# MoE chunk loop: rebased starting counts of the handshake semaphores on the tensor, scalar, vector and pool engines

A Trainium2 kernel in raw Bass, reviewed for correctness before it was run.

## The reference

~~~python
import jax, jax.numpy as jnp
from jax import lax
import numpy as np
D_MODEL = 1024
BATCH = 1
SEQ = 256
DEPTH = 2
DEC_BATCH = 8
DEC_SEQ = 1
PAST_LEN = 2048
PAGE_SIZE = 128
N_EVEN = (DEPTH + 1) // 2
N_ODD = DEPTH // 2
GLA_HEADS = 4
GLA_DV = D_MODEL // 2 // GLA_HEADS
GLA_DK = GLA_DV // 2
GLA_KW = GLA_HEADS * GLA_DK
GLA_VW = GLA_HEADS * GLA_DV
GLA_GATE_RANK = 16
GLA_TAU = 16.0
GLA_CHUNK = 16
CONV_CH = D_MODEL // 2
CONV_WIDTH = 31
IN0_SIZES = (GLA_KW, GLA_KW, GLA_VW, GLA_VW, GLA_GATE_RANK, 2 * CONV_CH)
IN0_WIDTH = sum(IN0_SIZES)
MIX0_WIDTH = GLA_VW + CONV_CH
POOL_WINDOWS = (2, 4, 8, 16)
POOL_GROUPS = len(POOL_WINDOWS)
POOL_GC = D_MODEL // POOL_GROUPS
POOL_BUF = max(POOL_WINDOWS) - 1
MOE_GROUPS = 4
MOE_EXPERTS = 4
MOE_TOPK = 2
MOE_FF = 512
ALPHA = (2 * DEPTH) ** 0.25
BETA = (8 * DEPTH) ** -0.25
LN_EPS = 1e-5
kernel_name = "hybrid_gla_conformer_pool_hmoe_step"
def _standardize(x):
    xf = x.astype(jnp.float32)
    mu = jnp.mean(xf, -1, keepdims=True)
    var = jnp.mean(jnp.square(xf - mu), -1, keepdims=True)
    return ((xf - mu) * lax.rsqrt(var + LN_EPS)).astype(x.dtype)
def layer_norm(x, gain, bias):
    return _standardize(x) * gain + bias
def ada_mod(c, w, b):
    m = jax.nn.silu(c) @ w + b
    shift, scale, gate = jnp.split(m, 3, axis=-1)
    return shift[:, None], scale[:, None], gate[:, None]
def gla_recurrence(q, k, v, log_a, s0):
    B, L = q.shape[:2]
    C = min(GLA_CHUNK, L)
    pad = (-L) % C
    f32 = jnp.float32
    q, k, v, log_a = (t.astype(f32) for t in (q, k, v, log_a))
    if pad:
        pw = ((0, 0), (0, pad), (0, 0), (0, 0))
        q, k, v, log_a = (jnp.pad(t, pw) for t in (q, k, v, log_a))
    n = (L + pad) // C
    def to_chunks(t):
        return t.reshape(B, n, C, GLA_HEADS, t.shape[-1]).transpose(1, 0, 3, 2, 4)
    mask = jnp.tril(jnp.ones((C, C), dtype=bool))[:, :, None]
    def step(s, inp):
        qc, kc, vc, ac = inp
        b = jnp.cumsum(ac, axis=2)
        o_inter = jnp.einsum('bhck,bhkv->bhcv', qc * jnp.exp(b), s)
        diff = b[:, :, :, None, :] - b[:, :, None, :, :]
        dec = jnp.where(mask, jnp.exp(jnp.where(mask, diff, 0.0)), 0.0)
        att = jnp.einsum('bhtk,bhsk,bhtsk->bhts', qc, kc, dec)
        o_intra = jnp.einsum('bhts,bhsv->bhtv', att, vc)
        b_last = b[:, :, -1]
        s_new = jnp.exp(b_last)[..., None] * s + jnp.einsum(
            'bhsk,bhsv->bhkv', kc * jnp.exp(b_last[:, :, None] - b), vc)
        return s_new, o_inter + o_intra
    s_fin, o = lax.scan(step, s0.astype(f32),
                        (to_chunks(q), to_chunks(k), to_chunks(v), to_chunks(log_a)))
    o = o.transpose(1, 0, 3, 2, 4).reshape(B, n * C, GLA_HEADS, GLA_DV)[:, :L]
    return o, s_fin.astype(s0.dtype)
def mixer_even(h, s_gla, conv_buf, w_in, w_a2, b_a, gla_norm_g, conv_w, conv_b,
               conv_ln_g, conv_ln_b, w_out):
    B, L, _ = h.shape
    z = h @ w_in
    q, k, v, g, a_lr, u = jnp.split(z, np.cumsum(IN0_SIZES)[:-1].tolist(), axis=-1)
    q = q.reshape(B, L, GLA_HEADS, GLA_DK) * (GLA_DK ** -0.5)
    k = k.reshape(B, L, GLA_HEADS, GLA_DK)
    v = v.reshape(B, L, GLA_HEADS, GLA_DV)
    log_a = jax.nn.log_sigmoid((a_lr @ w_a2 + b_a).astype(jnp.float32)) / GLA_TAU
    log_a = log_a.reshape(B, L, GLA_HEADS, GLA_DK)
    o, s_new = gla_recurrence(q, k, v, log_a, s_gla)
    o = _standardize(o.astype(h.dtype)).reshape(B, L, GLA_VW) * gla_norm_g
    o = o * jax.nn.silu(g)
    ua, ug = jnp.split(u, 2, axis=-1)
    glu = ua * jax.nn.sigmoid(ug)
    full = jnp.concatenate([conv_buf.astype(glu.dtype), glu], axis=1)
    y = lax.conv_general_dilated(full, conv_w[:, None, :].astype(full.dtype), window_strides=(1,),
                                 padding='VALID', dimension_numbers=('NWC', 'WIO', 'NWC'),
                                 feature_group_count=CONV_CH) + conv_b
    y = jax.nn.silu(layer_norm(y, conv_ln_g, conv_ln_b))
    new_buf = full[:, -(CONV_WIDTH - 1):]
    return jnp.concatenate([o, y], axis=-1) @ w_out, s_new, new_buf
def mixer_odd(h, pool_buf, start_pos, w_grp, pool_scale, w_out):
    B, L, D = h.shape
    full = jnp.concatenate([pool_buf.astype(h.dtype), h], axis=1)
    cs = jnp.cumsum(full.astype(jnp.float32), axis=1)
    cs = jnp.concatenate([jnp.zeros((B, 1, D), jnp.float32), cs], axis=1)
    end = cs[:, POOL_BUF + 1:]
    pos = start_pos + jnp.arange(L)
    outs = []
    for gi, w in enumerate(POOL_WINDOWS):
        sl = slice(gi * POOL_GC, (gi + 1) * POOL_GC)
        start = cs[:, POOL_BUF + 1 - w: POOL_BUF + 1 - w + L, sl]
        cnt = jnp.minimum(w, pos + 1).astype(jnp.float32)[None, :, None]
        outs.append((end[..., sl] - start) / cnt)
    pooled = jnp.concatenate(outs, axis=-1).astype(h.dtype) - h
    mixed = jnp.einsum('blgc,gcd->blgd', pooled.reshape(B, L, POOL_GROUPS, POOL_GC), w_grp)
    mixed = mixed.reshape(B, L, D) * pool_scale
    return mixed @ w_out, full[:, -POOL_BUF:]
def hier_moe(h, w_coarse, b_coarse, w_fine, b_fine, w_gate, w_up, w_down):
    B, L, D = h.shape
    t = h.reshape(-1, D)
    pc = jax.nn.softmax((t @ w_coarse + b_coarse).astype(jnp.float32), axis=-1)
    pg, gidx = lax.top_k(pc, 1)
    fine_logits = jnp.einsum('td,gde->tge', t, w_fine) + b_fine
    fine_sel = jnp.take_along_axis(fine_logits, gidx[:, :, None], axis=1)[:, 0]
    pf = jax.nn.softmax(fine_sel.astype(jnp.float32), axis=-1)
    vals, eidx = lax.top_k(pf, MOE_TOPK)
    wts = pg * (vals / jnp.sum(vals, -1, keepdims=True))
    fine_w = jnp.sum(jax.nn.one_hot(eidx, MOE_EXPERTS) * wts[..., None], axis=1)
    comb = (jax.nn.one_hot(gidx[:, 0], MOE_GROUPS)[:, :, None] * fine_w[:, None, :]).astype(t.dtype)
    out = jnp.zeros_like(t)
    for g in range(MOE_GROUPS):
        hid = jax.nn.silu(jnp.einsum('td,edf->tef', t, w_gate[g])) * jnp.einsum('td,edf->tef', t, w_up[g])
        out = out + jnp.einsum('tef,efd->td', hid * comb[:, g, :, None], w_down[g])
    return out.reshape(B, L, D)
def trunk(x, c, s_gla, s_conv, s_pool, start_pos, p):
    new_gla, new_conv, new_pool = [], [], []
    for layer in range(DEPTH):
        i = layer // 2
        shift, scale, gate = ada_mod(c, p['w_ada'][layer, 0], p['b_ada'][layer, 0])
        h = x * (1 + scale) + shift
        if layer % 2 == 0:
            m, sg, sc = mixer_even(h, s_gla[i], s_conv[i], p['w_in_even'][i], p['w_a2'][i], p['b_a'][i],
                                   p['gla_norm_g'][i], p['conv_w'][i], p['conv_b'][i], p['conv_ln_g'][i],
                                   p['conv_ln_b'][i], p['w_out_even'][i])
            new_gla.append(sg)
            new_conv.append(sc)
        else:
            m, sp = mixer_odd(h, s_pool[i], start_pos, p['w_grp_pool'][i], p['pool_scale'][i],
                              p['w_out_odd'][i])
            new_pool.append(sp)
        x = layer_norm(ALPHA * x + (1 + gate) * m, p['ln_g'][layer, 0], p['ln_b'][layer, 0])
        shift, scale, gate = ada_mod(c, p['w_ada'][layer, 1], p['b_ada'][layer, 1])
        h = x * (1 + scale) + shift
        m = hier_moe(h, p['w_coarse'][layer], p['b_coarse'][layer], p['w_fine'][layer], p['b_fine'][layer],
                     p['w_gate'][layer], p['w_up'][layer], p['w_down'][layer])
        x = layer_norm(ALPHA * x + (1 + gate) * m, p['ln_g'][layer, 1], p['ln_b'][layer, 1])
    return x, jnp.stack(new_gla), jnp.stack(new_conv), jnp.stack(new_pool)
def setup_inputs(seed: int = 0) -> dict:
    key = jax.random.key(seed)
    ks = iter(jax.random.split(key, 40))
    nrm = lambda shape, s: jax.random.normal(next(ks), shape, jnp.float32) * s
    D = D_MODEL
    return {
        "x_prompt": nrm((BATCH, SEQ, D), 1.0),
        "x_sample": nrm((DEC_BATCH, DEC_SEQ, D), 1.0),
        "state_gla": nrm((N_EVEN, DEC_BATCH, GLA_HEADS, GLA_DK, GLA_DV), 1.0),
        "state_conv": nrm((N_EVEN, DEC_BATCH, CONV_WIDTH - 1, CONV_CH), 0.5),
        "state_pool": nrm((N_ODD, DEC_BATCH, POOL_BUF, D), 1.0),
        "c_prompt": nrm((BATCH, D), 1.0),
        "c_sample": nrm((DEC_BATCH, D), 1.0),
        "w_ada": nrm((DEPTH, 2, D, 3 * D), 0.2 * D ** -0.5),
        "b_ada": nrm((DEPTH, 2, 3 * D), 0.02),
        "ln_g": 1.0 + nrm((DEPTH, 2, D), 0.02),
        "ln_b": nrm((DEPTH, 2, D), 0.02),
        "w_in_even": nrm((N_EVEN, D, IN0_WIDTH), D ** -0.5),
        "w_a2": nrm((N_EVEN, GLA_GATE_RANK, GLA_KW), GLA_GATE_RANK ** -0.5),
        "b_a": nrm((N_EVEN, GLA_KW), 0.1),
        "gla_norm_g": 1.0 + nrm((N_EVEN, GLA_VW), 0.02),
        "conv_w": nrm((N_EVEN, CONV_WIDTH, CONV_CH), CONV_WIDTH ** -0.5),
        "conv_b": nrm((N_EVEN, CONV_CH), 0.02),
        "conv_ln_g": 1.0 + nrm((N_EVEN, CONV_CH), 0.02),
        "conv_ln_b": nrm((N_EVEN, CONV_CH), 0.02),
        "w_out_even": nrm((N_EVEN, MIX0_WIDTH, D), BETA * MIX0_WIDTH ** -0.5),
        "w_grp_pool": nrm((N_ODD, POOL_GROUPS, POOL_GC, POOL_GC), POOL_GC ** -0.5),
        "pool_scale": 1.0 + nrm((N_ODD, D), 0.1),
        "w_out_odd": nrm((N_ODD, D, D), BETA * D ** -0.5),
        "w_coarse": nrm((DEPTH, D, MOE_GROUPS), D ** -0.5),
        "b_coarse": nrm((DEPTH, MOE_GROUPS), 0.01),
        "w_fine": nrm((DEPTH, MOE_GROUPS, D, MOE_EXPERTS), D ** -0.5),
        "b_fine": nrm((DEPTH, MOE_GROUPS, MOE_EXPERTS), 0.01),
        "w_gate": nrm((DEPTH, MOE_GROUPS, MOE_EXPERTS, D, MOE_FF), D ** -0.5),
        "w_up": nrm((DEPTH, MOE_GROUPS, MOE_EXPERTS, D, MOE_FF), D ** -0.5),
        "w_down": nrm((DEPTH, MOE_GROUPS, MOE_EXPERTS, MOE_FF, D), BETA * MOE_FF ** -0.5),
    }
def reference(x_prompt, x_sample, state_gla, state_conv, state_pool, c_prompt, c_sample,
              w_ada, b_ada, ln_g, ln_b, w_in_even, w_a2, b_a, gla_norm_g, conv_w, conv_b,
              conv_ln_g, conv_ln_b, w_out_even, w_grp_pool, pool_scale, w_out_odd,
              w_coarse, b_coarse, w_fine, b_fine, w_gate, w_up, w_down):
    p = dict(w_ada=w_ada, b_ada=b_ada, ln_g=ln_g, ln_b=ln_b, w_in_even=w_in_even, w_a2=w_a2, b_a=b_a,
             gla_norm_g=gla_norm_g, conv_w=conv_w, conv_b=conv_b, conv_ln_g=conv_ln_g,
             conv_ln_b=conv_ln_b, w_out_even=w_out_even, w_grp_pool=w_grp_pool, pool_scale=pool_scale,
             w_out_odd=w_out_odd, w_coarse=w_coarse, b_coarse=b_coarse, w_fine=w_fine, b_fine=b_fine,
             w_gate=w_gate, w_up=w_up, w_down=w_down)
    z_gla = jnp.zeros((N_EVEN, BATCH) + state_gla.shape[2:], state_gla.dtype)
    z_conv = jnp.zeros((N_EVEN, BATCH) + state_conv.shape[2:], state_conv.dtype)
    z_pool = jnp.zeros((N_ODD, BATCH) + state_pool.shape[2:], state_pool.dtype)
    y_prompt, g_p, cv_p, pl_p = trunk(x_prompt, c_prompt, z_gla, z_conv, z_pool, 0, p)
    y_sample, g_s, cv_s, pl_s = trunk(x_sample, c_sample, state_gla, state_conv, state_pool, PAST_LEN, p)
    return (y_prompt, y_sample, g_p, cv_p, pl_p, g_s, cv_s, pl_s)
_drawn_inputs = setup_inputs
def setup_inputs(seed=0):
    import zlib
    import numpy as np
    out = dict(_drawn_inputs(seed))
    spreads = {}
    factors = {'gla_norm_g': 91.664,
     'conv_b': 7.001,
     'conv_ln_g': 82.606,
     'conv_ln_b': 84.382,
     'b_coarse': 8.0,
     'b_fine': 24.025}
    for name, (base, spread) in spreads.items():
        noise = np.random.default_rng([zlib.crc32(name.encode()), seed]).standard_normal(out[name].shape)
        drawn = base * np.exp(spread * noise) if base else spread * noise
        out[name] = __import__('jax').numpy.asarray(drawn.astype(out[name].dtype))
    for name, factor in factors.items():
        out[name] = (out[name] * factor).astype(out[name].dtype)
    return out
~~~

## The kernel before

This version passed the check below.

Parts that the change does not touch are left out, as marked.

~~~python
from contextlib import ExitStack
import numpy as np
import concourse.bass as bass
from concourse import mybir
F32 = mybir.dt.float32
I32 = mybir.dt.int32
ALU = mybir.AluOpType
ACT = mybir.ActivationFunctionType
AX_X = mybir.AxisListType.X
P = 128
D = 1024
KD = D // P
SEQ = 256
NS = 8
T = SEQ + NS
TT = 3
HEADS, DK, DV = 4, 64, 128
TAPS = 31
HIST = TAPS - 1
CC = 4
PBUF = 15
WINDOWS = (2, 4, 8, 16)
EXPERTS = 16
FF = 512
KF = FF // P
C = 64
MAXCH = EXPERTS + (2 * T) // C + 1
ALPHA = (2 * 2) ** 0.25
EPS = 1e-5
TAU = 16.0
LEVELS = 7
NONE = 8192.0
FAR = 1e30
ADA_UNITS = 6
V_LNG, V_LNB, V_BA, V_GN, V_CB, V_CLG, V_CLB, V_PS, V_CW = 96, 128, 160, 162, 166, 170, 174, 178, 186
V_ALL = V_CW + TAPS * CC
K_ID, K_ONE, K_TRI = 0, 128, 256
K_MASK = 384
K_IOTA = K_MASK + 8 * 128
K_RCNT = K_IOTA + C
K_SELB = K_RCNT + 4 * SEQ
K_SELP = K_SELB + NS * C
K_SELC = K_SELP + 4 * NS
K_VALID = K_SELC + 2 * NS
K_DESC = K_VALID + TT
K_ALL = K_DESC + 4
U_ADA = [0, 11, 17, 25]
U_IN = 6
U_OE = 23
U_PRE = 31
RING = 6
U_OO = U_PRE + 3 * 16
MOE_BASE = [U_PRE, U_OO + 2]
def shape_constants():
# ... lines 55 to 76 left out
    k[:, K_DESC:K_DESC + 4] = np.arange(4, 0, -1)
    return k
class Steps:
    def __init__(self, eng, sem):
        self.eng, self.sem, self.value, self.done = eng, sem, {}, []
    def __call__(self, ins, signal=None):
# ... lines 83 to 85 left out
        self.done.append((s, self.value[s.name]))
        return ins
    def sync(self, back=0):
        if len(self.done) > back:
            self.eng.wait_ge(*self.done[-1 - back])
def build(nc, I, O):
    with ExitStack() as ctx:
        def sb(name, shape, dt=F32):
            return ctx.enter_context(nc.sbuf_tensor(name, shape, dt))
        def sem(name):
            return ctx.enter_context(nc.semaphore(name))
# ... lines 97 to 102 left out
        t2 = sb("t2", [P, KD, T])
        acc = sb("acc", [P, KD, T])
        htm = sb("htm", [P, TT, D])
        stat = sb("stat", [P, T])
# ... lines 107 to 112 left out
        def part(cols, restart=None):
# ... lines 114 to 117 left out
            assert used[0] <= 9984, used[0]
            return work[:, a:a + cols]
        q_ = part(2 * T, 0).rearrange("p (a t) -> p a t", t=T)
        k_ = part(2 * T).rearrange("p (a t) -> p a t", t=T)
# ... lines 122 to 127 left out
        bcum = part(2 * SEQ)
        hf, t1f, t2f, af = (b[:, :, :].rearrange("p k t -> p (k t)") for b in (h, t1, t2, acc))
        dE = t1f[:, 0:4 * SEQ]
        qt = hf[:, 0:4 * SEQ].rearrange("p (a t) -> p a t", a=2)
# ... lines 132 to 147 left out
        PW = 16 + SEQ
# ... lines 149 to 158 left out
        sig = part(KF * C).rearrange("p (k n) -> p k n", k=KF)
        hid = part(KF * C).rearrange("p (k n) -> p k n", k=KF)
        ysb = part(KD * C).rearrange("p (k n) -> p k n", k=KD)
        ytm = part(D)
        sct = part(T)
        lg = part(TT * 20).rearrange("p (t n) -> p t n", t=TT)
        mask = part(TT * EXPERTS).rearrange("p (t n) -> p t n", t=TT)
# ... lines 166 to 186 left out
        bank = [ctx.enter_context(nc.psum_tensor(f"bank{i}", [P, 512], F32)) for i in range(8)]
        ADA = bank[7]
# ... lines 189 to 195 left out
        def E(name):
            if name not in ev:
                ev[name] = sem(name)
            return ev[name]
        def unit_free(eng, u):
            if u >= U_OO:
# ... lines 202 to 206 left out
            else:
                s = max(i for i in range(4) if U_ADA[i] <= u)
                eng.wait_ge(E("ada_units"), ADA_UNITS * s + u - U_ADA[s] + 1)
        def unit_ready(pe, u):
            pe.wait_ge(unit_in[u % RING], 16 * (u // RING + 1))
        def slot(u, m):
            return ring[:, u % RING, :].rearrange("p (k n) -> p k n", k=m)
        def bcast(ap, shape):
            return ap.broadcast_to(shape)
        w_in = I["w_in_even"][0]
        zcols = {"q": 0, "k": 256, "v": 512, "g": 1024, "alr": 1536, "ua": 1552, "ug": 2064}
        def ksplit(ap):
            return ap.rearrange("(k p) n -> p k n", p=P)
        stream = []
        for s in (0, ):
# ... lines 222 to 228 left out
        M = [{n: sem(f"{n}{l}") for n in (
            "table_ready", "hot_ready", "sel_ready", "hot_weighted", "selw_ready", "gather_done", "selwt_done",
            "gateup_done", "down_done", "yt_done", "scatter_products", "hg_copied", "sig_done", "t_done",
            "hid_done", "y_copied", "yt_copied_a", "yt_copied_d", "sct_copied", "scatter_adds", "zeroed",
            "slots_moved")} for l in range(2)]
        VEC_ROWS = []
# ... lines 235 to 241 left out
        N_ROWS, N_SMALL, N_ROUTE, N_HIST = len(VEC_ROWS), 8, 14, 2
        Z_TILES = ([("alr", 0)] + [("qk", n) for n in range(4)] + [("la", n) for n in range(2)]
                   + [(nm, n) for nm in ("ug", "ua", "v", "g") for n in range(4)])
        Z_BY = ["d" if nm in ("la", "ua") else "a" for nm, _ in Z_TILES]
        Z_COUNT = {w: Z_BY.count(w) for w in "ad"}
# ... lines 247 to 250 left out
        def _(sp):
# ... lines 252 to 259 left out
            def expert_unit(l, i, e1):
                name = ("w_gate", "w_up", "w_down")[i]
                w = I[name][l].rearrange("g e d f -> (g e) d f")[e1]
                if not isinstance(e1, int):
                    w = w.rearrange("a d f -> (a d) f")
                return w.rearrange("(k p) n -> p k n", p=P)
            def fill_first_two(l, free):
                for n in range(RING):
# ... lines 268 to 271 left out
            def fill_rest(l):
                sp.wait_ge(M[l]["table_ready"], 1)
                with sp.Fori(1, EXPERTS // 2) as ep:
                    for j in range(2):
                        e = sp.snap(2 * ep + j)
                        chunks = sp.value_load(tab[l][0:1, bass.ds(e - 1, 1)], min_val=1, max_val=MAXCH)
                        for i in range(3):
# ... lines 279 to 299 left out
        def _(pe):
# ... lines 301 to 323 left out
                pe.wait_ge(E("ln_sq"), idx + 1)
                column_sums("ln_var", [t2[:, k, :] for k in range(KD)], bank[1][:, 0:T])
            def token_major(use, src):
                pe.wait_ge(E("tm_src"), use + 1)
                for t in range(TT):
                    n = min(P, T - t * P)
                    for hf in range(2):
                        b = bank[2 * t + hf]
                        for m in range(4):
                            last = tr(b[0:n, P * m:P * (m + 1)], src[:, 4 * hf + m, t * P:t * P + n], ident)
                        last.then_inc(E("tm_tr"), 1)
            def routing(l):
                for t in range(TT):
                    n = min(P, T - t * P)
                    o = bank[6][0:n, 20 * t:20 * t + 20]
                    for k in range(KD):
                        mm(o, h[:, k, t * P:t * P + n], wr[:, l, k, :], start=(k == 0), stop=False)
                    last = mm(o, ones[0:1, 0:n], br[0:1, l, :], start=False, stop=True)
                last.then_inc(E("route_logits"), 1)
            def ranks(l):
                pe.wait_ge(E("route_mask"), l + 1)
                for t in range(TT + 1):
                    o = bank[7][:, EXPERTS * t:EXPERTS * (t + 1)]
                    n = min(t + 1, TT)
                    for i in range(n):
                        last = mm(o, tri if i == t else ones, mask[:, i, :], start=(i == 0), stop=(i == n - 1))
                last.then_inc(E("route_ranks"), 1)
            def moe(l):
                m = M[l]
                G, GU, Y, YT, ST, SC = bank[0], bank[1], bank[2], (bank[3], bank[4]), bank[5], (bank[6], bank[7])
                def gather(outputs=None):
                    for f in range(KD):
                        if f == KD - 1 and outputs is not None:
                            pe.wait_ge(m["y_copied"], outputs)
                        for t in range(TT):
                            last = mm(G[:, C * f:C * (f + 1)], htm[:, t, P * f:P * (f + 1)], sel[:, t, :],
                                      start=(t == 0), stop=(t == TT - 1))
                    last.then_inc(m["gather_done"], 1)
                def scatter(g, adds):
                    pe.wait_ge(m["yt_copied_a"], g)
                    pe.wait_ge(m["yt_copied_d"], g)
                    pe.wait_ge(m["sct_copied"], g)
                    for f in range(KD):
                        pe.wait_ge(m["scatter_adds"], adds[f])
                        mm(SC[f % 2][:, 0:T], ytm[0:C, P * f:P * (f + 1)], sct[0:C, :],
                           start=True, stop=True).then_inc(m["scatter_products"], 1)
                def adds_before(g):
                    return [pe.snap(g * KD + max(f - 1, 0)) for f in range(KD)]
                pe.wait_ge(E("tm_a"), TT * (l + 1))
                pe.wait_ge(E("tm_d"), TT * (l + 1))
                pe.wait_ge(m["zeroed"], 1)
                pe.wait_ge(m["table_ready"], 1)
                pe.wait_ge(m["sel_ready"], 1)
                gather()
                with pe.Fori(0, EXPERTS // 2) as ep:
                    for j in range(2):
                        u = MOE_BASE[l] + 3 * j
                        lo = pe.value_load(tab[l][0:1, bass.ds(2 * ep + j, 1)], min_val=0, max_val=MAXCH)
                        hi = pe.value_load(tab[l][0:1, bass.ds(2 * ep + j + 1, 1)], min_val=1, max_val=MAXCH)
                        filled = [pe.snap((ep + ((u + i) // RING + 1)) * 16) for i in range(3)]
                        wg, wu, wd = slot(u, KD), slot(u + 1, KD), slot(u + 2, KF)
                        with pe.Fori(lo, hi) as g:
                            g1 = pe.snap(g + 1)
                            g2 = pe.snap(g + 2)
                            adds = adds_before(g)
                            pe.wait_ge(m["hg_copied"], g1)
                            pe.wait_ge(m["hid_done"], g)
                            for i, w in enumerate((wg, wu)):
                                pe.wait_ge(unit_in[(u + i) % RING], filled[i])
                                for f in range(KF):
                                    c0 = C * (KF * i + f)
                                    for k in range(KD):
                                        last = mm(GU[:, c0:c0 + C], w[:, k, P * f:P * (f + 1)], hg[:, k, :],
                                                  start=(k == 0), stop=(k == KD - 1))
                            last.then_inc(m["gateup_done"], 1)
                            pe.wait_ge(m["selw_ready"], g1)
                            scatter(g, adds)
                            for t in range(TT):
                                n = min(P, T - t * P)
                                last = tr(ST[0:C, t * P:t * P + n], selw[0:n, t, :], ident[0:n, 0:n])
                            last.then_inc(m["selwt_done"], 1)
                            pe.wait_ge(m["hid_done"], g1)
                            pe.wait_ge(m["y_copied"], g)
                            pe.wait_ge(unit_in[(u + 2) % RING], filled[2])
                            for f in range(KD):
                                for k in range(KF):
                                    last = mm(Y[:, C * f:C * (f + 1)], wd[:, k, P * f:P * (f + 1)], hid[:, k, :],
                                              start=(k == 0), stop=(k == KF - 1))
                            last.then_inc(m["down_done"], 1)
                            pe.wait_ge(m["sel_ready"], g2)
                            gather(g1)
                            for f in range(KD):
                                last = tr(YT[f // 4][0:C, P * (f % 4):P * (f % 4 + 1)], ysb[:, f, :], ident)
                            last.then_inc(m["yt_done"], 1)
                total = pe.value_load(tab[l][0:1, EXPERTS:EXPERTS + 1], min_val=EXPERTS, max_val=MAXCH)
                end = pe.snap(total + 1)
                adds = adds_before(total)
                pe.wait_ge(m["hg_copied"], end)
                scatter(total, adds)
            pe.wait_ge(s_con, 16)
            pe.wait_ge(s_rows, 16 * N_ROWS)
            for i, n in enumerate((96, 90, 124)):
                o = (0, 96, 186)[i]
                last = tr(bank[6][:, o:o + n], rowsA[0:n, i, :], ident[0:n, 0:n])
            last.then_inc(E("vec_tr"), 1)
            pe.wait_ge(E("silu_c"), 1)
            for k in range(KD):
                last = tr(bank[5][:, 9 * k:9 * k + 9], cs[0:9, 0, P * k:P * (k + 1)], ident[0:9, 0:9])
            last.then_inc(E("c_tr"), 1)
            pe.wait_ge(s_x, 32)
            for k in range(KD):
                if k >= 4:
                    pe.wait_ge(E("x_copied"), k - 3)
                for t in range(TT):
                    n = min(P, T - t * P)
                    last = tr(bank[k % 4][:, t * P:t * P + n], htm[0:n, t, P * k:P * (k + 1)], ident[0:n, 0:n])
                last.then_inc(E("x_tr"), 1)
            for n in range(ADA_UNITS):
                ada_unit(0, n)
            pe.wait_ge(E("h0_ready"), 1)
            for i, (name, n) in enumerate(Z_TILES):
                o = bank[i % 6]
                if i >= 6:
                    z_free(pe, i - 6)
                else:
                    pe.wait_ge(E("x_copied"), KD)
                    pe.wait_ge(E("cT_ready"), 1)
                if name == "alr":
                    pe.wait_ge(s_small, 16 * N_SMALL)
                    for k in range(KD):
                        last = mm(o[0:16, 0:T], walr[:, k, :], h[:, k, :], start=(k == 0), stop=(k == KD - 1))
                elif name == "la":
                    z_free(pe, 0)
                    last = mm(o[:, 0:T], wa2[0:16, P * n:P * (n + 1)], alr[0:16, :], start=True, stop=True)
                else:
                    u = U_IN + ("qk", "ug", "ua", "v", "g").index(name)
                    if n == 0:
# ... lines 461 to 549 left out
            OW = 4 * T // 3
# ... lines 551 to 572 left out
            pe.wait_ge(E("out0_src"), 1)
            projection("out0", U_OE, acc)
            for n in range(3):
                ada_unit(3, n)
# ... lines 577 to 619 left out
        def _(act):
            fn = nc.scalar.activation
            A = Steps(act, act_n)
            def copy(dst, src, signal=None, scale=1.0):
                return A(fn(dst, src, ACT.Copy, scale=scale), signal)
            act.dma_start(htm[:, 0:2, :], I["x_prompt"][0].rearrange("(t p) d -> p t d", p=P)).then_inc(s_x, 16)
            act.wait_ge(E("htm_zeroed"), 1)
# ... lines 627 to 688 left out
            OW = 4 * T // 3
            for i in range(3):
                A(fn(sq_flat[:, OW * i:OW * (i + 1)], bank[i][:, 0:OW], ACT.Sqrt, scale=1.0 / DV, bias=epsb[:, 0:1]),
                  E("on_std"))
            act.wait_ge(E("cn_var"), 1)
            A(fn(stat[:, :], bank[4][:, 0:T], ACT.Sqrt, scale=1.0 / FF, bias=epsb[:, 0:1]), E("cn_std"))
            act.wait_ge(E("cn_hat"), 1)
            for c in range(CC):
                A(fn(t2[:, 4 + c, :], t1[:, 4 + c, :], ACT.Sigmoid, scale=vec[:, V_CLG + c:V_CLG + c + 1],
                     bias=vec[:, V_CLB + c:V_CLB + c + 1]), E("cn_sig"))
            def layer_norm(idx):
                act.wait_ge(E("ln_c"), idx + 1)
                A(fn(t2[:, :, :], t1[:, :, :], ACT.Square), E("ln_sq"))
                act.wait_ge(E("ln_var"), idx + 1)
                A(fn(stat[:, :], bank[1][:, 0:T], ACT.Sqrt, scale=1.0 / D, bias=epsb[:, 0:1]), E("ln_std"))
            def token_major(use, dst):
                for t in range(TT):
                    n = min(P, T - t * P)
                    act.wait_ge(E("tm_tr"), 6 * use + 2 * t + 1)
                    copy(dst[0:n, t, 0:512], bank[2 * t][0:n, :], E("tm_a"))
            def routing(l):
                act.wait_ge(E("route_logits"), l + 1)
                act.wait_ge(E("logits_zeroed"), l + 1)
                for t in range(TT):
                    n = min(P, T - t * P)
                    copy(lg[0:n, t, :], bank[6][0:n, 20 * t:20 * t + 20])
                A.sync()
                copy(cnt[:, 0:1], con[:, 0:1], E("route_lg"))
                act.wait_ge(E("route_d1"), l + 1)
                A(fn(small[1], small[0], ACT.Exp), E("route_e1"))
                act.wait_ge(E("route_d2"), l + 1)
                A(fn(small[6], small[5], ACT.Exp), E("route_e2"))
            def moe(l):
                m = M[l]
                G, GU, Y, YT = bank[0], bank[1], bank[2], bank[3]
                flat = lambda ap: ap.rearrange("p k n -> p (k n)")
                act.wait_ge(m["table_ready"], 1)
                total = act.value_load(tab[l][0:1, EXPERTS:EXPERTS + 1], min_val=EXPERTS, max_val=MAXCH)
                act.wait_ge(m["gather_done"], 1)
                fn(flat(hg), G[:, :], ACT.Copy).then_inc(m["hg_copied"], 1)
                with act.Fori(0, total) as g:
                    g1, g2 = act.snap(g + 1), act.snap(g + 2)
                    act.wait_ge(m["gateup_done"], g1)
                    fn(flat(sig), GU[:, 0:KF * C], ACT.Sigmoid).then_inc(m["sig_done"], 1)
                    act.wait_ge(m["down_done"], g1)
                    fn(flat(ysb), Y[:, :], ACT.Copy).then_inc(m["y_copied"], 1)
                    act.wait_ge(m["gather_done"], g2)
                    fn(flat(hg), G[:, :], ACT.Copy).then_inc(m["hg_copied"], 1)
                    act.wait_ge(m["yt_done"], g1)
                    fn(ytm[0:C, 0:512], YT[0:C, :], ACT.Copy).then_inc(m["yt_copied_a"], 1)
            layer_norm(0)
            act.wait_ge(E("mix0_stored"), 1)
            routing(0)
            token_major(0, htm)
            moe(0)
            layer_norm(1)
            act.wait_ge(E("pool_rows_tr"), 1)
            for i in range(2):
                copy(prow[0:PBUF + NS, 512 * i:512 * (i + 1)], bank[4 + i][0:PBUF + NS, :], E("prow_copied"))
            for m in range(KD):
                act.wait_ge(E("grp_done"), m + 1)
                A(fn(t2[:, m, :], bank[m % 4][:, 0:T], ACT.Identity, scale=vec[:, V_PS + m:V_PS + m + 1]),
                  E("grp_copied"))
            layer_norm(2)
            routing(1)
            token_major(1, htm)
            moe(1)
            layer_norm(3)
            token_major(2, outb)
        @block.vector
        def _(dve):
            v = nc.vector
            S = Steps(dve, dve_n)
            def tt(out, a, b, op, signal=None):
                return S(v.tensor_tensor(out, a, b, op), signal)
            def ts(out, a, s1, s2, op0, op1, signal=None):
                return S(v.tensor_scalar(out, a, s1, s2, op0, op1), signal)
            def stt(out, a, s, b, op0, op1, signal=None):
                return S(v.scalar_tensor_tensor(out=out, in0=a, scalar=s, in1=b, op0=op0, op1=op1), signal)
            def one_op(out, a, s1, op, signal=None):
                return S(v.tensor_scalar(out, a, s1, None, op), signal)
            S(v.memset(htm[:, 2, :], 0.0), E("htm_zeroed"))
            S(v.memset(onef[:, :], 1.0))
            S(v.memset(epsb[:, :], EPS), E("small_consts"))
            S(v.memset(glu[:, :, 0:HIST], 0.0))
# ... lines 774 to 817 left out
            for i, (name, n) in enumerate(Z_TILES):
# ... lines 819 to 821 left out
                if name == "la":
                    one_op(la[:, n, :], bank[i % 6][:, 0:T], vec[:, V_BA + n:V_BA + n + 1], ALU.add, E("z_copied_d"))
                    if n == 1:
                        S.sync()
                        one_op(la2, la, -1.0, ALU.mult)
                        S.sync()
                        tt(la2, la2, la, ALU.max, E("la_abs"))
                else:
                    dve.wait_ge(E("z_copied_a"), Z_BY[:Z_TILES.index(("ug", n)) + 1].count("a"))
# ... lines 831 to 839 left out
            def tap(j, c):
                return vec[:, V_CW + j * CC + c:V_CW + j * CC + c + 1]
            S.sync()
            for c in range(CC):
# ... lines 844 to 921 left out
            OW = 4 * T // 3
# ... lines 923 to 943 left out
            S.sync()
            tt(acc[:, 0:4, :], t1[:, 0:4, :], g_, ALU.mult)
            dve.wait_ge(E("cn_std"), 1)
            S(v.reciprocal(stat[:, :], stat[:, :]))
# ... lines 948 to 950 left out
            for c in range(CC):
                ts(acc[:, 4 + c, :], t1[:, 4 + c, :], vec[:, V_CLG + c:V_CLG + c + 1],
                   vec[:, V_CLB + c:V_CLB + c + 1], ALU.mult, ALU.add)
            dve.wait_ge(E("cn_sig"), CC)
            S.sync()
            tt(acc[:, 4:8, :], acc[:, 4:8, :], t2[:, 4:8, :], ALU.mult, E("out0_src"))
            def projected(name, s):
                for m in range(KD):
# ... lines 959 to 971 left out
            def first_of(out, eq, top):
                S.sync()
                tt(eq, eq, con[:, K_DESC:K_DESC + 4].unsqueeze(1).broadcast_to([P, TT, 4]), ALU.mult)
                S.sync()
                S(v.tensor_reduce(top, eq, AX_X, ALU.max))
                S.sync()
                tt(out, eq, top.broadcast_to([P, TT, 4]), ALU.is_equal)
            def routing(l):
# ... lines 980 to 982 left out
                dve.wait_ge(E("route_lg"), l + 1)
                S(v.tensor_reduce(mx, lg[:, :, 0:4], AX_X, ALU.max))
                S.sync()
                tt(d1, lg[:, :, 0:4], wide(mx), ALU.subtract, E("route_d1"))
# ... lines 987 to 997 left out
                S.sync()
                S(v.tensor_reduce(m1, fs, AX_X, ALU.max))
                S.sync()
                tt(d2, fs, wide(m1), ALU.subtract, E("route_d2"))
# ... lines 1002 to 1006 left out
                S.sync()
                S(v.tensor_reduce(m2, f2, AX_X, ALU.max))
                S.sync()
                tt(eq, f2, wide(m2), ALU.is_equal)
# ... lines 1011 to 1047 left out
                for j in range(2, (T + C - 1) // C):
                    S.sync()
                    stt(nch, cnt, float(C * j), nch, ALU.is_gt, ALU.add)
                S.sync()
                S(v.tensor_tensor_scan(incl, onef[:, :], nch, 0.0, ALU.mult, ALU.add))
                S.sync()
                S(v.memset(tabf[:, 0:1], 0.0))
                S(v.tensor_copy(tabf[:, 1:EXPERTS + 1], incl))
                S.sync()
                S(v.tensor_copy(tab[l][:, :], tabf), M[l]["table_ready"])
                tt(cnt, incl, nch, ALU.subtract)
                S.sync()
                one_op(cnt, cnt, float(C), ALU.mult)
                S.sync()
                tt(rank, rank, cnt.unsqueeze(1).broadcast_to([P, TT, EXPERTS]), ALU.add)
                S.sync()
                gs = gslot.rearrange("p (i t) -> p i t", i=2)
                for i in range(2):
                    tt((prod, prod2)[i], rank, pick[i], ALU.mult)
                S.sync()
                for i in range(2):
                    S(v.tensor_reduce(gs[:, i, :], (prod, prod2)[i], AX_X, ALU.add))
                S.sync()
            def moe(l):
                m = M[l]
                GU, YT, ST, SC = bank[1], bank[4], bank[5], (bank[6], bank[7])
                flat = lambda ap: ap.rearrange("p k n -> p (k n)")
                gs = gslot.rearrange("p (i t) -> p i t", i=2)
                def hot_rows():
                    for i in range(2):
                        last = v.tensor_tensor(hot[i], iota.unsqueeze(1).broadcast_to([P, TT, C]),
                                               gs[:, i, :].unsqueeze(2).broadcast_to([P, TT, C]), ALU.is_equal)
                    last.then_inc(m["hot_ready"], 1)
                def move_slots():
                    v.tensor_scalar(gslot, gslot, -float(C), None, ALU.add).then_inc(m["slots_moved"], 1)
                def add(f):
                    return v.tensor_tensor(acc[:, f, :], acc[:, f, :], SC[f % 2][:, 0:T], ALU.add)\
                        .then_inc(m["scatter_adds"], 1)
                S(v.memset(acc[:, :, :], 0.0))
                S(v.memset(ytm, 0.0))
                S(v.memset(sct, 0.0), m["zeroed"])
                hot_rows()
                dve.wait_ge(m["hot_ready"], 1)
                move_slots()
                total = dve.value_load(tab[l][0:1, EXPERTS:EXPERTS + 1], min_val=EXPERTS, max_val=MAXCH)
                S.sync()
                with dve.Fori(0, total) as g:
                    g1, g2 = dve.snap(g + 1), dve.snap(g + 2)
                    g8 = [dve.snap(g * KD + f) for f in range(KD + 1)]
                    dve.wait_ge(m["sig_done"], g1)
                    v.tensor_tensor(flat(sig), flat(sig), GU[:, 0:KF * C], ALU.mult).then_inc(m["t_done"], 1)
                    dve.wait_ge(m["t_done"], g1)
                    v.tensor_tensor(flat(hid), flat(sig), GU[:, KF * C:2 * KF * C], ALU.mult)\
                        .then_inc(m["hid_done"], 1)
                    dve.wait_ge(m["selw_ready"], g1)
                    dve.wait_ge(m["slots_moved"], g1)
                    hot_rows()
                    dve.wait_ge(m["hot_ready"], g2)
                    move_slots()
                    dve.wait_ge(m["scatter_adds"], g8[0])
                    for f in range(KD):
                        dve.wait_ge(m["scatter_products"], g8[f + 1])
                        add(f)
                    dve.wait_ge(m["selwt_done"], g1)
                    v.tensor_copy(sct[0:C, :], ST[0:C, 0:T]).then_inc(m["sct_copied"], 1)
                    dve.wait_ge(m["yt_done"], g1)
                    v.tensor_copy(ytm[0:C, 512:1024], YT[0:C, :]).then_inc(m["yt_copied_d"], 1)
                t8 = [dve.snap(total * KD + f) for f in range(KD + 1)]
                end = dve.snap(total + 1)
                dve.wait_ge(m["selw_ready"], end)
                dve.wait_ge(m["hg_copied"], end)
                dve.wait_ge(m["scatter_adds"], t8[0])
                for f in range(KD):
                    dve.wait_ge(m["scatter_products"], t8[f + 1])
                    add(f)
                dve.wait_ge(m["scatter_adds"], t8[8])
            def moe_and_residual(l):
                moe(l)
                for f in range(KD):
                    residual(2 * l + 1, f, acc[:, f, :])
                residual_samples(E("ln_r"))
            dve.wait_ge(E("mix0_stored"), 1)
            S(v.memset(lg[:, 2, :], 0.0), E("logits_zeroed"))
            routing(0)
            token_major(0, htm)
            moe_and_residual(0)
            layer_norm(1)
            modulate(2, E("pool_src"))
            S(v.memset(pa[:, :, 0:16], 0.0))
            S(v.memset(pb[:, :, 0:16], 0.0))
            S(v.tensor_copy(pa[:, :, 16:PW], h[:, :, 0:SEQ]))
            src, dst = pa, pb
            for i in range(4):
                S.sync()
                w = 2 ** i
                tt(dst[:, 2 * i:KD, 16:PW], src[:, 2 * i:KD, 16:PW], src[:, 2 * i:KD, 16 - w:PW - w], ALU.add)
                src, dst = dst, src
            S.sync()
            for g in range(4):
                ws = (pb, pa)[g % 2][:, 2 * g:2 * g + 2, 16:PW]
                rc = con[:, K_RCNT + SEQ * g:K_RCNT + SEQ * (g + 1)].unsqueeze(1).broadcast_to([P, 2, SEQ])
                tt(ws, ws, rc, ALU.mult)
            S.sync()
            for g in range(4):
                ws = (pb, pa)[g % 2][:, 2 * g:2 * g + 2, 16:PW]
                tt(t1[:, 2 * g:2 * g + 2, 0:SEQ], ws, h[:, 2 * g:2 * g + 2, 0:SEQ], ALU.subtract)
            dve.wait_ge(E("pool_hist_done"), 1)
            tt(psmp, h[:, :, SEQ:T], bank[6][:, 0:KD * NS].rearrange("p (k b) -> p k b", k=KD), ALU.add)
            S.sync()
            for g, w in enumerate(WINDOWS):
                stt(t1[:, 2 * g:2 * g + 2, SEQ:T], psmp[:, 2 * g:2 * g + 2, :], 1.0 / w, h[:, 2 * g:2 * g + 2, SEQ:T],
                    ALU.mult, ALU.subtract, E("pooled") if g == 3 else None)
            projected("out1", 2)
            layer_norm(2)
# ... lines 1162 to 1171 left out
        def _(pool):
# ... lines 1173 to 1187 left out
            for l in range(2):
                pool.dma_start(wr[:, l, :, 0:4], I["w_coarse"][l].rearrange("(k p) n -> p k n", p=P))\
                    .then_inc(s_mix1, 16)
                for g in range(4):
                    pool.dma_start(wr[:, l, :, 4 + 4 * g:8 + 4 * g],
                                   I["w_fine"][l, g].rearrange("(k p) n -> p k n", p=P)).then_inc(s_mix1, 16)
                pool.dma_start(br[0:1, l, 0:4], I["b_coarse"][l:l + 1, :]).then_inc(s_mix1, 16)
                pool.dma_start(br[0:1, l, 4:20], I["b_fine"][l:l + 1].rearrange("l g e -> l (g e)"))\
                    .then_inc(s_mix1, 16)
            store(O[6][0, :, 0:HIST - 1, :], I["state_conv"][0, :, 1:HIST, :])
            store(O[7][0, :, 0:PBUF - 1, :], I["state_pool"][0, :, 1:PBUF, :])
            pool.wait_ge(E("x_copied"), KD)
            st4 = state.rearrange("p b (a n) -> p b a n", a=2)
            for a in range(2):
                pool.dma_start(st4[:, :, a, :], I["state_gla"][0, :, 2 * a:2 * a + 2].rearrange("b h k v -> (h k) b v"))\
                    .then_inc(s_state, 16)
            pool.wait_ge(E("gfin_copied"), 1)
            for a in range(2):
                store(O[2][0, 0, 2 * a:2 * a + 2].rearrange("h k v -> (h k) v"), gfin[:, a, :])
            pool.wait_ge(E("state_new"), 1)
            for a in range(2):
                store(O[5][0, :, 2 * a:2 * a + 2].rearrange("b h k v -> (h k) b v"), st4[:, :, a, :])
            pool.wait_ge(E("conv_rows_copied"), 1)
            store(O[3][0, 0], conv_rows[0:HIST, :])
            store(O[6][0, :, HIST - 1, :], conv_rows[HIST:HIST + NS, :])
            pool.wait_ge(s_out, 16 * stores[0])
            pool.nop().then_inc(E("mix0_stored"), 1)
            def moe(l):
                m = M[l]
                flat = lambda ap: ap.rearrange("p k n -> p (k n)")
                w = wsel.rearrange("p (i t) -> p i t", i=2)
                pool.wait_ge(m["table_ready"], 1)
                total = pool.value_load(tab[l][0:1, EXPERTS:EXPERTS + 1], min_val=EXPERTS, max_val=MAXCH)
                end = pool.snap(total + 1)
                with pool.Fori(0, end) as g:
                    g1 = pool.snap(g + 1)
                    w1, w2 = pool.snap(g * 2 + 1), pool.snap(g * 2 + 2)
                    pool.wait_ge(m["hot_ready"], g1)
                    pool.wait_ge(m["gather_done"], g)
                    v.tensor_tensor(flat(sel), flat(hot[0]), flat(hot[1]), ALU.add).then_inc(m["sel_ready"], 1)
                    pool.wait_ge(m["sel_ready"], g1)
                    for i in range(2):
                        v.tensor_tensor(hot[i], hot[i], w[:, i, :].unsqueeze(2).broadcast_to([P, TT, C]), ALU.mult)\
                            .then_inc(m["hot_weighted"], 1)
                    pool.wait_ge(m["hot_weighted"], w2)
                    pool.wait_ge(m["selwt_done"], g)
                    v.tensor_tensor(flat(selw), flat(hot[0]), flat(hot[1]), ALU.add).then_inc(m["selw_ready"], 1)
            moe(0)
            pool.wait_ge(E("ln_r"), 2)
            pool.dma_start(wgrp, I["w_grp_pool"][0].rearrange("g (c p) n -> p g c n", p=P)).then_inc(s_hist, 16)
            pool.dma_start(pbuf[0:NS * PBUF, :], I["state_pool"][0].rearrange("b j d -> (b j) d")).then_inc(s_hist, 16)
            pool.wait_ge(E("prow_copied"), 2)
            store(O[4][0, 0], prow[0:PBUF, :])
            store(O[7][0, :, PBUF - 1, :], prow[PBUF:PBUF + NS, :])
            moe(1)
            for t in range(TT):
                pool.wait_ge(E("tm_a"), 2 * TT + t + 1)
                pool.wait_ge(E("tm_d"), 2 * TT + t + 1)
                if t < 2:
                    store(O[0][0, P * t:P * (t + 1), :], outb[:, t, :])
                else:
                    store(O[1][:, 0, :], outb[0:NS, t, :])
            pool.wait_ge(s_out, 16 * stores[0])
_INS = ["x_prompt", "x_sample", "state_gla", "state_conv", "state_pool", "c_prompt", "c_sample", "w_ada", "b_ada",
        "ln_g", "ln_b", "w_in_even", "w_a2", "b_a", "gla_norm_g", "conv_w", "conv_b", "conv_ln_g", "conv_ln_b",
        "w_out_even", "w_grp_pool", "pool_scale", "w_out_odd", "w_coarse", "b_coarse", "w_fine", "b_fine",
        "w_gate", "w_up", "w_down"]
_OUTS = [(1, SEQ, D), (NS, 1, D), (1, 1, HEADS, DK, DV), (1, 1, HIST, FF), (1, 1, PBUF, D),
         (1, NS, HEADS, DK, DV), (1, NS, HIST, FF), (1, NS, PBUF, D)]
def kernel(**inputs):
    import concourse.bacc as bacc
    from concourse.bass_utils import run_bass_kernel_spmd as run
    nc = bacc.Bacc("TRN2", target_bir_lowering=False, num_devices=1)
    arrays, ins = {}, {}
    for name in _INS:
        arrays["in_" + name] = np.ascontiguousarray(inputs[name])
    arrays["in_shape_constants"] = shape_constants()
    for name, a in arrays.items():
        ins[name[3:]] = nc.dram_tensor(name, a.shape, mybir.dt.from_np(a.dtype), kind="ExternalInput").ap()
    outs = [nc.dram_tensor(f"out_{i}", s, F32, kind="ExternalOutput").ap() for i, s in enumerate(_OUTS)]
    build(nc, ins, outs)
    r = run(nc, [arrays], core_ids=[0])
    return tuple(r.results[0][f"out_{i}"] for i in range(len(_OUTS)))
~~~

## The change

The expert loop had waits whose first trip asked for zero, with the initial state covered separately by one `zeroed` signal. The change gives each such semaphore an explicit starting credit. The credit is either the memset that prepares the buffer (`acc`, `hid`, `sct`, `ytm[:, 512:1024]`) or a `sem_inc` from the engine that owns the count. Every matching wait moves up by that credit, so first and later trips follow the same rule with positive targets.

~~~diff
--- before.py
+++ after.py
@@ -358,20 +358,22 @@
                         for t in range(TT):
                             last = mm(G[:, C * f:C * (f + 1)], htm[:, t, P * f:P * (f + 1)], sel[:, t, :],
                                       start=(t == 0), stop=(t == TT - 1))
                     last.then_inc(m["gather_done"], 1)
-                def scatter(g, adds):
-                    pe.wait_ge(m["yt_copied_a"], g)
-                    pe.wait_ge(m["yt_copied_d"], g)
-                    pe.wait_ge(m["sct_copied"], g)
+                def scatter(g1, adds):
+                    pe.wait_ge(m["yt_copied_a"], g1)
+                    pe.wait_ge(m["yt_copied_d"], g1)
+                    pe.wait_ge(m["sct_copied"], g1)
                     for f in range(KD):
                         pe.wait_ge(m["scatter_adds"], adds[f])
                         mm(SC[f % 2][:, 0:T], ytm[0:C, P * f:P * (f + 1)], sct[0:C, :],
                            start=True, stop=True).then_inc(m["scatter_products"], 1)
                 def adds_before(g):
-                    return [pe.snap(g * KD + max(f - 1, 0)) for f in range(KD)]
+                    return [pe.snap((g + 1) * KD + max(f - 1, 0)) for f in range(KD)]
                 pe.wait_ge(E("tm_a"), TT * (l + 1))
                 pe.wait_ge(E("tm_d"), TT * (l + 1))
+                pe.sem_inc(m["gather_done"], 1)
+                pe.sem_inc(m["selwt_done"], 1)
                 pe.wait_ge(m["zeroed"], 1)
                 pe.wait_ge(m["table_ready"], 1)
                 pe.wait_ge(m["sel_ready"], 1)
                 gather()
@@ -386,9 +388,9 @@
                             g1 = pe.snap(g + 1)
                             g2 = pe.snap(g + 2)
                             adds = adds_before(g)
                             pe.wait_ge(m["hg_copied"], g1)
-                            pe.wait_ge(m["hid_done"], g)
+                            pe.wait_ge(m["hid_done"], g1)
                             for i, w in enumerate((wg, wu)):
                                 pe.wait_ge(unit_in[(u + i) % RING], filled[i])
                                 for f in range(KF):
                                     c0 = C * (KF * i + f)
@@ -396,31 +398,31 @@
                                         last = mm(GU[:, c0:c0 + C], w[:, k, P * f:P * (f + 1)], hg[:, k, :],
                                                   start=(k == 0), stop=(k == KD - 1))
                             last.then_inc(m["gateup_done"], 1)
                             pe.wait_ge(m["selw_ready"], g1)
-                            scatter(g, adds)
+                            scatter(g1, adds)
                             for t in range(TT):
                                 n = min(P, T - t * P)
                                 last = tr(ST[0:C, t * P:t * P + n], selw[0:n, t, :], ident[0:n, 0:n])
                             last.then_inc(m["selwt_done"], 1)
-                            pe.wait_ge(m["hid_done"], g1)
-                            pe.wait_ge(m["y_copied"], g)
+                            pe.wait_ge(m["hid_done"], g2)
+                            pe.wait_ge(m["y_copied"], g1)
                             pe.wait_ge(unit_in[(u + 2) % RING], filled[2])
                             for f in range(KD):
                                 for k in range(KF):
                                     last = mm(Y[:, C * f:C * (f + 1)], wd[:, k, P * f:P * (f + 1)], hid[:, k, :],
                                               start=(k == 0), stop=(k == KF - 1))
                             last.then_inc(m["down_done"], 1)
                             pe.wait_ge(m["sel_ready"], g2)
-                            gather(g1)
+                            gather(g2)
                             for f in range(KD):
                                 last = tr(YT[f // 4][0:C, P * (f % 4):P * (f % 4 + 1)], ysb[:, f, :], ident)
                             last.then_inc(m["yt_done"], 1)
                 total = pe.value_load(tab[l][0:1, EXPERTS:EXPERTS + 1], min_val=EXPERTS, max_val=MAXCH)
                 end = pe.snap(total + 1)
                 adds = adds_before(total)
                 pe.wait_ge(m["hg_copied"], end)
-                scatter(total, adds)
+                scatter(end, adds)
             pe.wait_ge(s_con, 16)
             pe.wait_ge(s_rows, 16 * N_ROWS)
             for i, n in enumerate((96, 90, 124)):
                 o = (0, 96, 186)[i]
@@ -723,17 +725,19 @@
                 G, GU, Y, YT = bank[0], bank[1], bank[2], bank[3]
                 flat = lambda ap: ap.rearrange("p k n -> p (k n)")
                 act.wait_ge(m["table_ready"], 1)
                 total = act.value_load(tab[l][0:1, EXPERTS:EXPERTS + 1], min_val=EXPERTS, max_val=MAXCH)
-                act.wait_ge(m["gather_done"], 1)
+                act.sem_inc(m["y_copied"], 1)
+                act.sem_inc(m["yt_copied_a"], 1)
+                act.wait_ge(m["gather_done"], 2)
                 fn(flat(hg), G[:, :], ACT.Copy).then_inc(m["hg_copied"], 1)
                 with act.Fori(0, total) as g:
-                    g1, g2 = act.snap(g + 1), act.snap(g + 2)
+                    g1, g3 = act.snap(g + 1), act.snap(g + 3)
                     act.wait_ge(m["gateup_done"], g1)
                     fn(flat(sig), GU[:, 0:KF * C], ACT.Sigmoid).then_inc(m["sig_done"], 1)
                     act.wait_ge(m["down_done"], g1)
                     fn(flat(ysb), Y[:, :], ACT.Copy).then_inc(m["y_copied"], 1)
-                    act.wait_ge(m["gather_done"], g2)
+                    act.wait_ge(m["gather_done"], g3)
                     fn(flat(hg), G[:, :], ACT.Copy).then_inc(m["hg_copied"], 1)
                     act.wait_ge(m["yt_done"], g1)
                     fn(ytm[0:C, 0:512], YT[0:C, :], ACT.Copy).then_inc(m["yt_copied_a"], 1)
             layer_norm(0)
@@ -1082,19 +1086,23 @@
                     v.tensor_scalar(gslot, gslot, -float(C), None, ALU.add).then_inc(m["slots_moved"], 1)
                 def add(f):
                     return v.tensor_tensor(acc[:, f, :], acc[:, f, :], SC[f % 2][:, 0:T], ALU.add)\
                         .then_inc(m["scatter_adds"], 1)
-                S(v.memset(acc[:, :, :], 0.0))
-                S(v.memset(ytm, 0.0))
-                S(v.memset(sct, 0.0), m["zeroed"])
+                for f in range(KD):
+                    v.memset(acc[:, f, :], 0.0).then_inc(m["scatter_adds"], 1)
+                v.memset(hid, 0.0).then_inc(m["hid_done"], 1)
+                v.memset(sct, 0.0).then_inc(m["sct_copied"], 1)
+                v.memset(ytm[:, 512:1024], 0.0).then_inc(m["yt_copied_d"], 1)
+                S(v.memset(ytm[:, 0:512], 0.0), m["zeroed"])
                 hot_rows()
                 dve.wait_ge(m["hot_ready"], 1)
                 move_slots()
                 total = dve.value_load(tab[l][0:1, EXPERTS:EXPERTS + 1], min_val=EXPERTS, max_val=MAXCH)
                 S.sync()
                 with dve.Fori(0, total) as g:
                     g1, g2 = dve.snap(g + 1), dve.snap(g + 2)
                     g8 = [dve.snap(g * KD + f) for f in range(KD + 1)]
+                    added = dve.snap((g + 1) * KD)
                     dve.wait_ge(m["sig_done"], g1)
                     v.tensor_tensor(flat(sig), flat(sig), GU[:, 0:KF * C], ALU.mult).then_inc(m["t_done"], 1)
                     dve.wait_ge(m["t_done"], g1)
                     v.tensor_tensor(flat(hid), flat(sig), GU[:, KF * C:2 * KF * C], ALU.mult)\
@@ -1103,25 +1111,26 @@
                     dve.wait_ge(m["slots_moved"], g1)
                     hot_rows()
                     dve.wait_ge(m["hot_ready"], g2)
                     move_slots()
-                    dve.wait_ge(m["scatter_adds"], g8[0])
+                    dve.wait_ge(m["scatter_adds"], added)
                     for f in range(KD):
                         dve.wait_ge(m["scatter_products"], g8[f + 1])
                         add(f)
-                    dve.wait_ge(m["selwt_done"], g1)
+                    dve.wait_ge(m["selwt_done"], g2)
                     v.tensor_copy(sct[0:C, :], ST[0:C, 0:T]).then_inc(m["sct_copied"], 1)
                     dve.wait_ge(m["yt_done"], g1)
                     v.tensor_copy(ytm[0:C, 512:1024], YT[0:C, :]).then_inc(m["yt_copied_d"], 1)
                 t8 = [dve.snap(total * KD + f) for f in range(KD + 1)]
                 end = dve.snap(total + 1)
                 dve.wait_ge(m["selw_ready"], end)
                 dve.wait_ge(m["hg_copied"], end)
-                dve.wait_ge(m["scatter_adds"], t8[0])
+                added = dve.snap((total + 1) * KD)
+                dve.wait_ge(m["scatter_adds"], added)
                 for f in range(KD):
                     dve.wait_ge(m["scatter_products"], t8[f + 1])
                     add(f)
-                dve.wait_ge(m["scatter_adds"], t8[8])
+                dve.wait_ge(m["scatter_adds"], dve.snap((total + 2) * KD))
             def moe_and_residual(l):
                 moe(l)
                 for f in range(KD):
                     residual(2 * l + 1, f, acc[:, f, :])
@@ -1222,16 +1231,16 @@
                 with pool.Fori(0, end) as g:
                     g1 = pool.snap(g + 1)
                     w1, w2 = pool.snap(g * 2 + 1), pool.snap(g * 2 + 2)
                     pool.wait_ge(m["hot_ready"], g1)
-                    pool.wait_ge(m["gather_done"], g)
+                    pool.wait_ge(m["gather_done"], g1)
                     v.tensor_tensor(flat(sel), flat(hot[0]), flat(hot[1]), ALU.add).then_inc(m["sel_ready"], 1)
                     pool.wait_ge(m["sel_ready"], g1)
                     for i in range(2):
                         v.tensor_tensor(hot[i], hot[i], w[:, i, :].unsqueeze(2).broadcast_to([P, TT, C]), ALU.mult)\
                             .then_inc(m["hot_weighted"], 1)
                     pool.wait_ge(m["hot_weighted"], w2)
-                    pool.wait_ge(m["selwt_done"], g)
+                    pool.wait_ge(m["selwt_done"], g1)
                     v.tensor_tensor(flat(selw), flat(hot[0]), flat(hot[1]), ALU.add).then_inc(m["selw_ready"], 1)
             moe(0)
             pool.wait_ge(E("ln_r"), 2)
             pool.dma_start(wgrp, I["w_grp_pool"][0].rearrange("g (c p) n -> p g c n", p=P)).then_inc(s_hist, 16)
~~~

## The check

The check is the build for the chip, then a run in the instruction-level simulator with its race detector on. The run must end, and the outputs must be finite and agree with the reference within bounds. The ways it can end:

A. it passes
B. a data race: two accesses to the same memory (SBUF, PSUM or DRAM) that nothing orders, a PSUM bank conflict among them
C. a semaphore race: a wait that different increments can meet, or an increment or clear that is not ordered with a wait and can change what the wait sees
D. deadlock or hang: instructions wait on each other for ever, whether the build finds the cycle, the simulator stops, or the run times out
E. NaN or inf turns up in an output or on the way
F. wrong values: finite, but they differ from the reference by more than the check allows
G. a read of memory that was never written or still holds another tile's data, or an access out of bounds
H. the build refuses the kernel: no space, an operand or instruction that the hardware rules do not allow, or a check of the builder such as low-precision accumulation
I. the chip stops the program with an error

## The review, before the run

The main risk is an off-by-one between a credit and its waits. Below, g is the trip and `total` is at most MAXCH = 25.

**`scatter_adds`** (DVE only).
- Eight `acc[:, f, :]` memsets give 8, and each trip adds 8.
- DVE waits `(g + 1) * KD`: 8 on trip 0, 16 on trip 1.
- PE waits `(g + 1) * KD + max(f - 1, 0)`. At g=0, f=2 that is 9, which is add(0), the last reader of bank 6.
- The tail waits `(total + 1) * KD` and ends at `(total + 2) * KD`, which is 8 + 8·total + 8. The maximum is 216.
- `scatter_products` has no credit and its waits are unchanged.

**`hid_done`** (DVE only).
- The `hid` memset gives 1.
- PE waits `g1` before overwriting GU (bank 1) and `g2` before reading `hid`.
- On trip 0 these are 1 and 2; the product that raises it to 2 follows `sig_done`, hence gate/up. No cycle.

**`gather_done`** (PE only).
- The `sem_inc` gives 1 and the prologue gather gives 2.
- ACT waits 2, then g+3. Trip g's gather produces g+3.
- Pool waits g+1. On trip 0 the credit meets it, and the real gather cannot come first because it needs `sel_ready`.
- On Pool's last trip, g = total, it needs total+1, which exists.

**`selwt_done`** (PE only).
- Pool waits g+1 before overwriting `selw`; DVE waits g+2 before reading ST.
- Trip g's transposes produce g+2.

**`y_copied`, `yt_copied_a`** (ACT only).
- One `sem_inc` each.
- Down waits `y_copied` ≥ g+1, so Y in bank 2 is drained. `gather(g2)` waits g+2, so this trip's `ysb` is ready.
- `scatter(g1, adds)` waits g+1, meaning the credit plus g copies. The final `scatter(end, adds)` waits total+1.

**`sct_copied`, `yt_copied_d`** (DVE only).
- One memset each, and the same g+1 in scatter.
- `sct_copied` ≥ g+1 also protects ST (bank 5) before the next transposes. The `yt_copied` pair protects YT (banks 3 and 4).

**Sequencer increments.** The Trainium skill's PSUM page warns that a sequencer-only increment does not signal completion of earlier engine work. Here none stands for data. In particular, ACT's `yt_copied_a` credit does not prove that `ytm[:, 0:512]` is zeroed. That is covered by `S(v.memset(ytm[:, 0:512], 0.0), m["zeroed"])` and PE's retained `pe.wait_ge(m["zeroed"], 1)`. ACT's first write of that half follows `yt_done`, hence the same PE wait.

**Same-engine ordering on DVE.** `S.sync()` before the loop waits on `zeroed`, the last memset, so all earlier memsets are complete. DVE's rewrite of `hid` also follows PE's `hid_done` wait. The raw memsets bypass `Steps` consistently, so its counts stay right.

**New early write of `hid`.**
- It lives in the reused `work` arena.
- On layer 0, DVE has already waited for `mix0_stored`.
- On layer 1, the pool-phase accesses on PE and ACT are ordered before routing by `pool_hist_done` and the out1 projection.
- The unwaited `prow` store could matter only if it aliased `hid`. The old kernel also wrote `hid` in that layer without waiting for that store, and it passed.
- `sig`, `hid`, `ysb`, `ytm`, `sct`, `lg` are successive `part` calls with no restart shown, so routing data is not overwritten.

**Trip 0 progress.** PE credits → Pool `sel` → gather → `hg` → gate/up → `sig` → `hid` (2) → scatter, with adds interleaved → down → `ysb` → next gather → YT. Each wait has its producer earlier in this chain. M is built per layer, so layer 1 starts from zero.

**Semaphore ambiguity.** Each credit shares an engine with the later increments, and the wait it satisfies causally precedes the next one.

**Other.** Zeroed contents and arithmetic are unchanged. The old extents of `ytm`, `sct` and `acc` are fully covered. DVE holds one more register, `added`, which duplicates `g8[8]`.

Least trust: the four `sem_inc` calls, since the shown code otherwise attaches increments to instructions (`pool.nop().then_inc`). The builder and the detector must both accept them. The hidden SP waits come next: they would be one early if they used a rebased semaphore, but weight release naturally follows `gateup_done` and `down_done`, which are unchanged.

A 82%, B 4%, C 4%, D 4%, E 1%, F 1%, G 1%, H 3%, I 0%.

Forecast: A.

## The result

The version passed the check.

## Which parts matter

Each of these was run through the same check:

- the change without its part at lines 362 to 374 (from `def scatter(g, adds):`) of the kernel before: deadlocked ("DeadlockException: Deadlock detected! / simulate(): machine quiescent with 46 timeline(s) still parked — deadlock: /   core 0 I-1700: parked on DeviceAcquire { device: Engine { engine: PE, component: WAIT_STAGE }, role: OTHER, parts: DeviceParts { mask: 65535, mode: 0 } }")
- the change without its part at lines 390 to 406 (from `pe.wait_ge(m["hid_done"], g)`) of the kernel before: failed with a data race ("RaceCondition: Single-core race (core 0) / READ(work) without proper synchronization with prior op WRITE(work) which is DVE instruction #385, but this READ is only synchronized with DVE instructions through #384. / Prior Instruction I-3978 : DVE TensorCopy wait:S[selwt_done0]>=R[DVE_tmp_3936] out=[dt.float32@work_set+3328:[[9984, 64], [1, 264]]] in=[dt.float32@bank5_set:[[512, 64], [1, 264]]]  update:S[sct_copied0]++1")

## Why

It holds because every rebased semaphore got one credit (eight for `scatter_adds`), and every wait on it that is shown moved up by the same amount. The two runs with a part left out show what happens when one side moves alone.

**Credits on the tensor engine.** In code order, PE passes `pe.wait_ge(m["sel_ready"], 1)` and only then runs `gather()`, whose last matmul raises `gather_done`. Pool, in trip 0, passes `pool.wait_ge(m["gather_done"], g1)`, target 1, and only then issues the `sel` add that raises `sel_ready`. `pe.sem_inc(m["gather_done"], 1)` stands before PE's wait, so it breaks this ring.

The run without lines 362 to 374 lost both `sem_inc` calls and the raised `adds_before`, and it deadlocked. By the code, Pool waits for a `gather_done` of 1 that PE raises only after Pool's `sel_ready`. ACT's wait for 2 could not be met either. The message shows a PE wait stage parked but names no semaphore, so the exact ring is read from the code. The lost `adds_before` offset made waits lower, which cannot hang by itself.

**Scatter against the copies that feed it.** `scatter(g1, adds)` waits for `sct_copied`, `yt_copied_a` and `yt_copied_d` at g+1: the credit plus g copies. In trip 1 the target is 2, so trip 0's `v.tensor_copy(sct[0:C, :], ST[0:C, 0:T])` has finished.

The run without lines 390 to 406 kept `scatter(g, adds)`. Trip 1 then asked for 1, which the memset credit alone meets. The tool reported a READ(work) not ordered after the DVE TensorCopy that updates `sct_copied0`. In trip 0 that copy follows the scatter through `selwt_done` ≥ 2, so trip 1 is the earliest place for the race.

That part also held both `hid_done` waits and the `y_copied` wait. The code suggests they were not what failed:
- Trip g's `gather(g2)` already waits for `y_copied` ≥ g+2, which is what the next trip's down product asks.
- In the whole change, the `hid_done` ≥ g2 wait before the down product covers the next trip's GU overwrite. In this run that wait was lowered too, so the next point has to carry both.
- The scatter's last wait in trip g, `(g + 1) * KD + 6`, needs adds that DVE issues after that trip's `hid` product. This stands before both that trip's down product and the next trip's GU overwrite.

None of these waits was removed alone (not run).

**Accumulator.** Eight memsets of `acc[:, f, :]` raise `scatter_adds` to 8. DVE waits `(g + 1) * KD` before adding. PE's f=2 in trip 0 waits 9, so add(0) has read bank 6 before it is overwritten. The tail ends at `(total + 2) * KD`, which is 8 + 8·total + 8. An old target left in PE's `adds_before` would be one trip low and leave the last reader of a bank unordered (not run alone: the run that lost it deadlocked).

**Initial contents.** The ACT credit for `yt_copied_a` proves nothing about `ytm[:, 0:512]`. `S(v.memset(ytm[:, 0:512], 0.0), m["zeroed"])` and PE's kept wait on `zeroed` order that half. The other half, `sct` and `acc` carry the credit on the memset itself.

**Who may meet a wait.** Each credit comes from the engine that makes all later increments, and the next increment depends on a wait that the credit satisfies. The pass shows that the builder and the detector accept `sem_inc`. The ACT, DVE and Pool parts were not left out one at a time, so their separate need is not run.

## On a chip

No hardware run is shown. The Trainium skill's PSUM page says an increment made by the sequencer alone does not signal that earlier engine work is complete. By the code the four `sem_inc` credits stand for no data, so this rule should not bite on a chip.

## The review in hindsight

The forecast A was right. What decided it was the count kept per semaphore: one engine per semaphore, the credit, then first-trip and tail targets. Two of those counts were borne out by the runs. The review said of `gather_done` that "the real gather cannot come first because it needs `sel_ready`", and the run without PE's credits deadlocked. It read scatter's g+1 as "the credit plus g copies", and the run that left the call at g, along with three other waits, raced on the `sct` copy.

It also separated ACT's `yt_copied_a` credit from the zeroing of `ytm[:, 0:512]` and tied that half to `zeroed`, the one place where a credit is not carried by its memset.

Its least-trusted place, acceptance of `sem_inc`, was closed by the pass. It did not note that some of the moved waits, such as `y_copied` before the down product, are implied by other waits; that did not affect the outcome.

## What to carry to other kernels

When a semaphore gains a starting credit, list every wait on it across all engines and check that each moved by exactly the credit. A credit that is missing while the waits moved can close a ring on the first trip, as with `gather_done`. A wait that stayed while the credit was added can be met one trip early, as with `sct_copied`. A bare increment from a sequencer, with no wait or drain before it on that engine that covers the work, should stand for no data; the buffer's initial write then needs its own ordered signal.
